# A change to a kernel

A Trainium2 kernel in raw Bass. Each change is traced through the code before it is run; then its result is given, and at the end why.

## The inputs

From the reference program:

~~~python
D_MODEL = 1024
BATCH = 1
SEQ = 1024
DEPTH = 1
HEAD = 64
RMS_EPS = 1e-6
A_WIDTH = D_MODEL
A_HEADS = A_WIDTH // HEAD
DECAY_LORA = 64
ICL_LORA = 64
GATE_LORA = 128
VRES_LORA = 32
A_COLS = 3 * A_WIDTH + DECAY_LORA + ICL_LORA + GATE_LORA
A_SPLITS = (A_WIDTH, 2 * A_WIDTH, 3 * A_WIDTH, 3 * A_WIDTH + DECAY_LORA, 3 * A_WIDTH + DECAY_LORA + ICL_LORA)
GN_EPS = 64e-5
DILATION_GROUPS = ((128, 1), (512, 4), (2048, 16))
B_HEADS_PER_GROUP = 4
B_HEADS = B_HEADS_PER_GROUP * len(DILATION_GROUPS)
B_WIDTH = B_HEADS * HEAD
B_OUT = B_HEADS_PER_GROUP * HEAD
B_COLS = 3 * B_WIDTH
DIL_BLOCK = 128
ROPE_THETA = 10000.0
C_WIDTH = D_MODEL
C_GROUPS = 8
C_CHUNK = 128
C_COLS = 2 * C_WIDTH
LN_EPS = 1e-5
N_BRANCHES = 3
GATE_COLS = N_BRANCHES * D_MODEL
IN_COLS = A_COLS + B_COLS + C_COLS + GATE_COLS
IN_SPLITS = (A_COLS, A_COLS + B_COLS, A_COLS + B_COLS + C_COLS)
N_GROUPS = 4
EXPERTS_PER_GROUP = 8
N_EXPERTS = N_GROUPS * EXPERTS_PER_GROUP
TOP_K = 2
~~~

The reference program's inputs, by name, type and shape:

~~~text
x: float32 [1, 1024, 1024]
norm_mix: float32 [1, 1024]
w_in: float32 [1, 1024, 10752]
mu_a: float32 [1, 3328]
w_decay0: float32 [1, 1024]
w_decay2: float32 [1, 64, 1024]
a0: float32 [1, 1024]
a2: float32 [1, 64, 1024]
g2: float32 [1, 128, 1024]
k_k: float32 [1, 1024]
k_a: float32 [1, 1024]
r_k: float32 [1, 16, 64]
lnx_w: float32 [1, 1024]
lnx_b: float32 [1, 1024]
vres_mu: float32 [0, 32]
vres_w1: float32 [0, 1024, 32]
vres_w2: float32 [0, 32, 1024]
vres_b: float32 [0, 1024]
sgu_ln_w: float32 [1, 1024]
sgu_ln_b: float32 [1, 1024]
sgu_ws: float32 [1, 8, 128, 128]
sgu_bs: float32 [1, 8, 128]
gate_b: float32 [1, 3, 1024]
w_pa: float32 [1, 1024, 1024]
w_pb: float32 [1, 256, 1024]
w_pc: float32 [1, 1024, 1024]
w_out: float32 [1, 1024, 1024]
norm_ffn: float32 [1, 1024]
router_grp: float32 [1, 1024, 4]
router_grp_b: float32 [1, 4]
router_exp: float32 [1, 1024, 32]
router_exp_b: float32 [1, 32]
moe_w1: float32 [1, 32, 1024, 512]
moe_w3: float32 [1, 32, 1024, 512]
moe_w2: float32 [1, 32, 512, 1024]
norm_final: float32 [1024]
~~~

## The kernel

This version passes the check below. Parts that the changes do not touch are left out, as marked.

~~~python
from contextlib import ExitStack
import concourse.bass as bass
from concourse import mybir
import numpy as np
F32 = mybir.dt.float32
I32 = mybir.dt.int32
U32 = mybir.dt.uint32
U8 = mybir.dt.uint8
ALU = mybir.AluOpType
ACT = mybir.ActivationFunctionType
AX = mybir.AxisListType
ds = bass.ds
# ... lines 13 to 20 left out
PAIRS = A_WIDTH // P
CH = 64
# ... lines 23 to 30 left out
LEAD_UNITS = 2
LAST_WINDOW = LEAD_UNITS + 2 * (PAIRS - 1)
WIDE_UNITS = (*range(LEAD_UNITS), LAST_WINDOW, SIDE_UNITS - 1)
# ... lines 34 to 148 left out
    def after(self, name, i=0):
# ... lines 150 to 260 left out
def phase_rwkv(nc, x, table_rows, w_in, w_decay2, a2, g2, cd, hT, table, ident, ya_d, z_channel, z_token, blocks_g, blocks_t, blocks_n, w0, spare_w, w0_in):
    marks = []
    with ExitStack() as ctx:
        k = Kit(nc, "rwkv", ctx, marks)
        J = NCH // 2
        NG = 2
        GJ = J // NG
        M = 2 * J
        GM = M // NG
        one_bd = spare_w[:, 0, :]
# ... lines 271 to 282 left out
        kx, v, icl, pw, pinv, kk, sq, Y, y_out = (
            k.sb(n, [P, T]) for n in ("k", "v", "icl", "pw", "pinv", "kk", "sq", "Y", "y_out"))
        sig, Bh, Kh, cs = pinv, kk, sq, pw
# ... lines 286 to 288 left out
        G = k.sb("G", [P, M, 2, CH])
        Tt = k.sb("Tt", [P, M, CH])
        Nt = k.sb("Nt", [P, M, CH])
        Xf = k.sb("Xf", [P, GM, CH])
        ET = k.sb("ET", [P, 2, GJ, CH])
        RH = k.sb("RH", [P, 2, GJ, CH])
        LY = k.sb("LY", [P, 2, 2, GJ, CH])
        Sf = k.sb("Sf", [P, 2, CH])
# ... lines 297 to 307 left out
        scr = LY[:, :, :, :, :].rearrange("p c y j n -> p (c y j n)")
        pp = k.ps("pp", [P, 8, HALF])
# ... lines 310 to 320 left out
        side_copied = k.sem("side_copied")
        side_dve = k.sem("side_dve")
# ... lines 323 to 336 left out
        PM = sems("pe", "w a v kk rk g var gram turn Z0 X4 T4 N4 X5 N5 UT ER LY S Y")
        PA = sems("act", "k r v sig icl sq P Pinv root yroot yq TT Z0 U LY")
        PV = sems("dve", "kadd kk cs ka kf radd rk2 vadd kmax rp kn kt pl Kh rt at b bt Bh bonus G UP step nb "
                         "Xf T4 N4 N5 diag E RH S0 Sf Y vm vc Yv Yp Yn Yl Yb Yg")
# ... lines 341 to 350 left out
        def units(b):
            return pp[:, b, :].rearrange("p (m n) -> p m n", n=CH)
        def half(ap, h):
            return ap[:, h * HALF:(h + 1) * HALF]
# ... lines 355 to 366 left out
        def side_order(u):
            return SIDE_WIDE if u in WIDE_UNITS else SIDE_NARROW
        def side_product(u, name):
            return SIDE_STEPS * u + side_order(u).index(name)
        def side_bank(u, name):
            if u in WIDE_UNITS:
                return {"M2": 2, "M3": 2, "M5": 4}.get(name, 7)
            return 2 if name == "M3" else 7
        def copied(u, name):
            return 4 * u + ("x", "e1", "e2", "C21").index(name) + 1
        def dve_steps(u):
            return ("S1", "S3", "S2", "S4", "C11", "F", "C22", "C12")
        def summed(u, name):
            return sum(len(dve_steps(i)) for i in range(u)) + dve_steps(u).index(name) + 1
        PAIR_ORDER = ("M2", "M1", "M6", "M7", "M4", "M5", "M3")
# ... lines 382 to 387 stand in the diff
            return 4 * p + ("x", "e1", "e2", "C21").index(name) + 1
        def pair_added(p, name):
            return 3 * p + ("C11", "C22", "C12").index(name) + 1
        def pair_corner(tile, lower):
            return wt[1 - tile][:, HK * lower:HK * lower + HK, :]
        def pair_sum(i):
            return (Tt, Tt, Nt)[i][:, M // 2 * (i % 2):M // 2 * (i % 2) + M // 2, :].rearrange("p m n -> p (m n)").rearrange("p (k n) -> p k n", k=HK)
        def stage_product(p):
            return SIDE_STEPS * (LEAD_UNITS + 2 * p) if p + 1 < PAIRS else SIDE_STEPS * (LAST_WINDOW + 1)
        def stage_unit(p, g):
            return stage_product(p) // SIDE_STEPS + g
        def raw_of(u):
            return flat[:, 0:KT * 2 * P].rearrange("p (k n) -> p k n", k=KT) if u == 1 else side_raw[:, :, :]
        def corner(u, tile, lower):
# ... lines 402 to 419 left out
        def first_loads(sp):
            sp.dma_start(side_raw[:, :, :], weight_columns(w_in, 3 * A_WIDTH, 2 * P)).then_inc(lora_w_in, 16)
            for dst, src in ((one_bd, cd["ones_bd"]), (below[:, :], cd["below"]), (fold, cd["fold"]),
# ... lines 423 to 447 left out
        spare = G[:, :, :, :].rearrange("p m a n -> p (m a n)")
# ... lines 449 to 452 left out
        def _(sp):
# ... lines 454 to 462 left out
            for p in range(PAIRS):
# ... lines 464 to 474 left out
                sp.wait_ge(PV["G"], 4 * p + 4)
                for b in range(2 * BLOCKS):
                    rows, cols = b * GRID, b % BLOCKS * GRID
                    sp.dma_start(blocks_g[b * M:(b + 1) * M, :, :].rearrange("m s t -> s m t"),
                                 G[rows:rows + GRID, :, 0, cols:cols + GRID]).then_inc(diag_out, 16)
# ... lines 480 to 491 left out
                for src, dst in ((blocks_t, Tt), (blocks_n, Nt)):
# ... lines 493 to 503 left out
                for g in range(NG):
                    next_side(stage_unit(p, g) + 1)
# ... lines 506 to 513 left out
        def _(pe):
# ... lines 515 to 518 left out
                return mm
            def across(bank, lhsT, rhs, h):
                return pe.matmul(pp[:, bank, :], lhsT, half(rhs, h), start=True, stop=True)
            for j in range(2):
                lora_down(pe, j, 1, range(KT))
            pe.wait_ge(const_in, 6 * 16)
            B11, B21, B22 = hT[:, 0:HK, 0:HALF], hT[:, HK:KT, 0:HALF], hT[:, HK:KT, HALF:T]
            def factors(u, name):
                s1, s2, s3, s4 = sums_of(u)
                return {"M1": (corner(u, 0, 0), B11), "M2": (corner(u, 0, 1), B21), "M3": (s4, B22), "M4": (corner(u, 1, 1), T4),
                        "M5": (s1, T1), "M6": (s2, T2), "M7": (s3, T3)}[name]
            def ready(u, name):
                wide = u in WIDE_UNITS
                if name == side_order(u)[0]:
                    raw_landed(pe, u)
# ... lines 534 to 540 stand in the diff
                    if u == 0:
                        pe.wait_ge(PA["icl"], 2)
                    if u == 1:
                        pe.wait_ge(side_dve, summed(0, "C12"))
                    if u == LAST_WINDOW:
                        pe.wait_ge(PV["UP"], 8 * PAIRS)
                        pe.wait_ge(PV["G"], 4 * PAIRS)
                if name == "M6":
                    pe.wait_ge(side_dve, summed(u, "S4" if wide else "C11"))
                    if wide:
                        pe.wait_ge(side_copied, copied(u, "x"))
                    if u == 0:
                        pe.wait_ge(tsums, 4)
                if name == "M5" and wide and u == 1:
                    pe.wait_ge(side_dve, summed(0, "C22"))
                if name == "M5" and not wide:
                    pe.wait_ge(side_copied, copied(u, "C21"))
                if name == "M7":
                    pe.wait_ge(side_copied, copied(u, "e1"))
                if name == "M4":
                    pe.wait_ge(side_copied, copied(u, "e2"))
                if name == "M3":
                    pe.wait_ge(side_dve, summed(u, "C11"))
# ... lines 564 to 584 left out
            def side(n):
                for _ in range(n):
                    next(sides)
            def gap(p, g, i):
                if i or g or p + 1 == PAIRS:
                    side(4)
            def paired(p, name):
# ... lines 592 to 615 left out
                    pe.wait_ge(pair_copied, pair_copy(p, "x"))
                if name == "M3":
                    pe.wait_ge(pair_dve, pair_added(p, "C22"))
                fresh = name in ("M2", "M1", "M5")
                for c in range(HK):
                    mm = pe.matmul(pp[:, PAIR_BANK[name], :], left[:, c, :], right[:, c, :], start=fresh and c == 0, stop=c == HK - 1,
                                   skip_group_check=True)
                mm.then_inc(pair_mm, 1)
            def lora_w(p):
                pe.wait_ge(lw_in[0], 16 * p + 16)
                for h in range(2):
                    across(h, lw[:, 0, :], lo[:, 0, :], h).then_inc(PM["w"], 1)
            def lora_a(p):
                pe.wait_ge(lw_in[1], 16 * p + 16)
                for h in range(2):
# ... lines 631 to 641 stand in the diff
                    pe.wait_ge(pair_copied, pair_copy(p, "C21"))
                else:
                    pe.wait_ge(pair_dve, pair_added(p, "C12"))
                project(V_BANK[h], wt[2], h).then_inc(PM["v"], 1)
            def sum_rk(p):
                pe.wait_ge(PV["rk2"], p + 1)
                for h in range(2):
                    pe.wait_ge(PA["v"], 4 * p + 2 * h + 2)
                    across(V_BANK[h], one_bd, rn, h).then_inc(PM["rk"], 1)
            def lora_g(p, banks=(5, 6)):
                pe.wait_ge(lw_in[2], 16 * p + 16)
                if p + 2 < PAIRS:
                    pe.wait_ge(PV["bonus"], 2 * p + 6)
                elif p + 1 < PAIRS:
                    pe.wait_ge(PV["Yg"], 2 * p)
                for h in range(2):
                    across(banks[h], lw[:, 2, :], lo[:, 1, :], h).then_inc(PM["g"], 1)
            def sum_var(p, banks=(0, 1)):
                pe.wait_ge(PA["yq"], p + 1)
                if p + 2 < PAIRS:
                    pe.wait_ge(PA["sig"], 2 * (p + 2) + 2)
                if p + 1 == PAIRS:
                    pe.wait_ge(PV["Yg"], 2 * p)
                for h in range(2):
                    across(banks[h], one_bd, y_out, h).then_inc(PM["var"], 1)
            def grams(p, jj):
# ... lines 668 to 670 left out
                if 4 * p + jj >= 2:
                    pe.wait_ge(PV["UP"], 2 * (4 * p + jj - 1))
                    pe.wait_ge(PV["G"], 4 * p + jj - 1)
                if jj == 0 and p:
                    pe.wait_ge(PV["Y"], 2 * p)
                if jj == 1:
                    pe.wait_ge(side_dve, summed(LEAD_UNITS + 2 * p - 1, "C12"))
                for j in (2 * jj, 2 * jj + 1):
                    for b, x in enumerate((icl, kx)):
                        for h, c2 in ((0, 0), (1, 1), (0, 1), (1, 0)):
                            rows, tok = slice(h * CH, (h + 1) * CH), slice((2 * j + c2) * CH, (2 * j + c2 + 1) * CH)
                            col = (j % 2) * 256 + b * P
                            out = pp[c2 * CH:(c2 + 1) * CH, 2 * (jj % 2) + h, col:col + P]
                            mm = pe.matmul(out.rearrange("p (a t) -> p a t", a=2), x[rows, tok], RA[rows, lo_i:lo_i + 2, tok],
                                           start=True, stop=True)
                mm.then_inc(PM["gram"], 1)
            def turn(p, j):
                if j == 0:
                    pe.wait_ge(PV["Kh"], p + 1)
                    pe.wait_ge(PV["Bh"], p + 1)
                    pe.wait_ge(PV["vadd"], p + 1)
                    if p:
# ... lines 693 to 700 stand in the diff
                    pe.wait_ge(PA["TT"], 8 * p + j - 1)
                for a, x in enumerate((at, Kh, v, Bh)):
                    mm = pe.transpose(pp[:, turn_bank(j), a * P:(a + 1) * P], x[:, j * P:(j + 1) * P], ident[:, :])
                mm.then_inc(PM["turn"], 1)
            def by_half(bank, m, lhsT, rhs, n=CH):
                for c2 in range(2):
                    rows = slice(c2 * CH, (c2 + 1) * CH)
                    mm = pe.matmul(bank[rows, m, 0:n], lhsT[rows], rhs[rows], start=True, stop=True)
                return mm
            def z0(p, g):
                pe.wait_ge(PV["G"], 4 * p + 4)
                pe.wait_ge(PV["vc"], p + 1)
                if g:
                    pe.wait_ge(PA["Z0"], 2 * p + 1)
                else:
                    pe.wait_ge(PV["UP"], 8 * p + 8)
                for m in range(GM):
                    mm = by_half(units(3), m, G[:, g * GM + m, 1, :], TT[:, g * GM + m, 3, :])
                mm.then_inc(PM["Z0"], 1)
            def chunks(p, g):
                n = 2 * p + g
                ms = range(g * GM, (g + 1) * GM)
                if g == 0:
# ... lines 724 to 738 stand in the diff
                pe.wait_ge(PV["Xf"], 2 * n + 1)
                if n:
                    pe.wait_ge(PV["Y"], n)
                    pe.wait_ge(PA["LY"], n)
                for m in ms:
                    mm = by_half(units(1), m % GM, Nt[:, m, :], Xf[:, m % GM, :])
# ... lines 745 to 750 stand in the diff
                gap(p, g, 1)
                pe.wait_ge(PV["T4"], n + 1)
                for m in ms:
                    mm = by_half(units(0), m % GM, G[:, m, 0, :], Tt[:, m, :])
                mm.then_inc(PM["X5"], 1)
                if g == 0 and p:
                    lora_g(p - 1)
                gap(p, g, 2)
                pe.wait_ge(PV["Xf"], 2 * n + 2)
                pe.wait_ge(PV["N4"], n + 1)
                for m in ms:
                    mm = by_half(units(2), m % GM, Xf[:, m % GM, :], Nt[:, m, :])
                mm.then_inc(PM["N5"], 1)
                gap(p, g, 3)
                pe.wait_ge(PV["N5"], n + 1)
                pe.wait_ge(PA["Z0"], 2 * p + 2)
                if n:
                    pe.wait_ge(PV["Sf"], 8 * n)
                for m in ms:
                    wide = pp[:, 3 + m % GM // 4, :].rearrange("p (m n) -> p m n", n=P)
                    mm = by_half(wide, m % 4, Nt[:, m, :], TT[:, m, 0:2, :].rearrange("p a n -> p (a n)"), P)
# ... lines 772 to 774 left out
                for j in range(g * GJ, (g + 1) * GJ):
                    for h, c2 in ((0, 0), (1, 1), (0, 1), (1, 0)):
                        m, rows = mindex(j, h), slice(c2 * CH, (c2 + 1) * CH)
                        col = (j % GJ) * P
                        mm = pe.matmul(pp[h * CH:(h + 1) * CH, c2, col:col + P].rearrange("p (a t) -> p a t", a=2),
                                       TT[rows, m, 1, :], TT[rows, m, 4:6, :], start=True, stop=True)
                mm.then_inc(PM["ER"], 1)
                for y in range(2):
                    for j in range(g * GJ, (g + 1) * GJ):
                        for step in range(2):
                            for h, c2 in ((0, 0), (1, 1), (0, 1), (1, 0)):
                                m, rows = mindex(j, h), slice(c2 * CH, (c2 + 1) * CH)
                                col = y * GJ * CH + (j % GJ) * CH
                                out = pp[h * CH:(h + 1) * CH, 2 + c2, col:col + CH]
                                if y == 0:
                                    pair = ((4, 0), (2, 3))[step]
                                else:
                                    pair = ((0, 5), (3, 6))[step]
                                mm = pe.matmul(out, TT[rows, m, pair[0], :], TT[rows, m, pair[1], :],
                                               start=step == 0, stop=step == 1)
                mm.then_inc(PM["LY"], 1)
                gap(p, g, 5)
                pe.wait_ge(PV["RH"], n + 1)
                pe.wait_ge(PA["LY"], n + 1)
                if g == 0:
                    pe.wait_ge(PV["S0"], p + 1)
                for i in range(2 * GJ):
                    c = 8 * g + i
                    j, c2 = i // 2, i % 2
                    if i or g:
# ... lines 805 to 811 stand in the diff
                        mm = pe.matmul(pp[rows, 1, c2 * 256 + j * CH:c2 * 256 + (j + 1) * CH], Sf[rows, c % 2, :], RH[rows, c2, j, :],
# ... lines 813 to 819 stand in the diff
            pe.wait_ge(lora_dve, 5)
            lora_w(0)
            paired(0, "M7")
            lora_a(0)
            for name in ("M4", "M5"):
                paired(0, name)
            side(4)
            paired(0, "M3")
            project_v(0, 0)
            sum_kk(0)
            project_v(0, 1)
            side(12)
            sum_rk(0)
            side(4 * SIDE_STEPS * LEAD_UNITS - 16)
            for p in range(PAIRS):
# ... lines 835 to 838 left out
                if p + 1 == PAIRS:
                    pe.wait_ge(PA["TT"], 8 * p + 8)
                    side(14)
                if p + 1 < PAIRS:
                    paired(p + 1, "M2")
                    paired(p + 1, "M1")
                    z0(p, 0)
                    paired(p + 1, "M6")
                    lora_w(p + 1)
                    paired(p + 1, "M7")
                    lora_a(p + 1)
                    paired(p + 1, "M4")
                    if p:
                        sum_var(p - 1)
                    paired(p + 1, "M5")
                    z0(p, 1)
                    paired(p + 1, "M3")
# ... lines 856 to 862 stand in the diff
                    side(14)
                    z0(p, 1)
                for g in range(NG):
                    chunks(p, g)
            pe.wait_ge(PV["Y"], 2 * PAIRS)
            lora_g(PAIRS - 1, (0, 3))
            side(4)
            sum_var(PAIRS - 1, (5, 6))
            side(4 * SIDE_STEPS - 4)
        @block.scalar
        def _(act):
            def pair_copy_to(p, name):
                product, dst = {"x": ("M2", half(kx, 0)), "e1": ("M6", half(kx, 1)), "e2": ("M7", half(r_of(p), 1)),
                                "C21": ("M4", half(r_of(p), 0))}[name]
                act.wait_ge(pair_mm, pair_product(p, product))
# ... lines 878 to 883 left out
            for h in range(2):
                for j in range(2):
                    act.wait_ge(lora_mm, 2 * h + j + 1)
                    act.activation(half(lo[:, j, :], h), pp[:, LORA_BANK[h][j], :], ACT.Copy, scale=lom[:, j:j + 1]).then_inc(lora_act, 1)
# ... lines 888 to 892 left out
            def shifted_k(p):
                if p >= 2:
                    act.wait_ge(PV["Y"], 2 * p - 2)
                act.wait_ge(pair_dve, pair_added(p, "C12"))
                act.activation(scr[:, 1:T], kx[:, 0:T - 1], ACT.Copy, scale=column(MU_K, p)).then_inc(PA["k"], 1)
            def shifted_r(p):
                act.wait_ge(PV["kadd"], 2 * p + 2)
                act.wait_ge(pair_dve, pair_added(p, "C22"))
                act.wait_ge(pair_copied, pair_copy(p, "C21"))
                act.activation(scr[:, 1:T], r_of(p)[:, 0:T - 1], ACT.Copy, scale=column(MU_R, p)).then_inc(PA["r"], 1)
            def shifted_v(p, h):
                act.wait_ge(PV["radd"], 2 * p + 2)
                act.wait_ge(PM["v"], 2 * p + h + 1)
                act.activation(half(v, h), pp[:, V_BANK[h], :], ACT.Copy, scale=rest(MU_V, p)).then_inc(PA["v"], 1)
                n = HALF - h
                act.activation(scr[:, h * HALF + 1:h * HALF + 1 + n], pp[:, V_BANK[h], 0:n], ACT.Copy,
                               scale=column(MU_V, p)).then_inc(PA["v"], 1)
            def decay_gate(p):
# ... lines 911 to 913 left out
                for h in range(2):
                    act.wait_ge(PM["w"], 2 * p + h + 1)
                    act.activation(half(sig, h), pp[:, h, :], ACT.Sigmoid, bias=column(W0, p)).then_inc(PA["sig"], 1)
            def rate_gate(p):
                if p:
                    act.wait_ge(PM["gram"], 4 * p)
                for h in range(2):
                    act.wait_ge(PM["a"], 2 * p + h + 1)
                    act.activation(half(icl, h), pp[:, RATE_BANK[h], :], ACT.Sigmoid, bias=column(A0, p)).then_inc(PA["icl"], 1)
            def squares(p):
# ... lines 924 to 926 left out
                act.activation(sq[:, :], kx[:, :], ACT.Square, scale=column(K_K, p)).then_inc(PA["sq"], 1)
# ... lines 928 to 932 left out
            def root(p):
                act.wait_ge(PV["kmax"], 2 * p + 2)
                act.activation(sq[:, :], sq[:, :], ACT.Sqrt).then_inc(PA["root"], 1)
            def yroot(p):
                act.wait_ge(PV["Yv"], p + 1)
# ... lines 938 to 943 left out
            def side_copy(u, name, dst, stored):
# ... lines 945 to 947 left out
                act.activation(side_z[dst][:, :], pp[:, side_bank(u, name), :], ACT.Copy).then_inc(side_copied, 1)
# ... lines 949 to 957 left out
            def store_c11(u):
                act.wait_ge(side_dve, summed(u, "C11"))
                side_store(u, "x", 0, 0)
            def store_c12(u):
                act.wait_ge(side_dve, summed(u, "C12"))
                side_store(u, "e1", 0, 1)
            def store_c22(u):
                act.wait_ge(side_dve, summed(u, "C22"))
                side_store(u, "e2", 1, 1)
            def copy_c21(u):
                side_copy(u, "M4", "x", 2 * u + 1)
                act.wait_ge(side_copied, copied(u, "C21"))
# ... lines 970 to 985 left out
            def side_narrow(u, i):
                if i == 0:
                    side_copy(u, "M2", "x", 2 * u)
                    if u - 1 not in WIDE_UNITS:
                        store_c12(u - 1)
                if i == 2:
                    side_copy(u, "M6", "e1", u)
                    store_c11(u)
                if i == 3:
                    side_copy(u, "M7", "e2", u)
                if i == 4:
                    copy_c21(u)
                if i == 6:
                    store_c22(u)
# ... lines 1000 to 1003 left out
            def z0(p, g):
                act.wait_ge(PM["Z0"], 2 * p + g + 1)
                act.activation(TT[:, g * GM:(g + 1) * GM, 0, :], units(3), ACT.Copy).then_inc(PA["Z0"], 1)
            def chunks(p, g):
                n = 2 * p + g
                u = stage_unit(p, g)
                if g or p + 1 == PAIRS:
                    side_narrow(u, 0)
                for i in range(1, 4):
                    side_narrow(u, i)
                act.wait_ge(PM["UT"], n + 1)
                act.activation(TT[:, g * GM:(g + 1) * GM, 0:2, :].rearrange("p m a n -> p m (a n)"),
                               bank2(3).rearrange("p (m n) -> p m n", n=P), ACT.Copy).then_inc(PA["U"], 1)
                side_narrow(u, 4)
                act.wait_ge(PM["LY"], n + 1)
                if n:
                    act.wait_ge(PV["Y"], n)
                if g == 0 and p + 1 < PAIRS:
                    act.wait_ge(PV["vadd"], p + 2)
# ... lines 1023 to 1028 stand in the diff
            rate_gate(0)
            pair_copy_to(0, "C21")
            side_wide(0, "M1")
            shifted_k(0)
            squares(0)
            shifted_r(0)
            shifted_v(0, 0)
            root(0)
            shifted_v(0, 1)
            decays(0)
            for u in range(LEAD_UNITS):
                for name in SIDE_WIDE[u == 0:]:
                    side_wide(u, name)
            for p in range(PAIRS):
                for j in range(8):
# ... lines 1044 to 1049 left out
                if p + 1 < PAIRS:
                    pair_copy_to(p + 1, "x")
                    z0(p, 0)
                    pair_copy_to(p + 1, "e1")
                    decay_gate(p + 1)
                    pair_copy_to(p + 1, "e2")
                    rate_gate(p + 1)
                    pair_copy_to(p + 1, "C21")
                    if p:
                        yroot(p - 1)
                    z0(p, 1)
                    act.wait_ge(PV["vadd"], p + 1)
                    shifted_k(p + 1)
                    squares(p + 1)
                    shifted_r(p + 1)
# ... lines 1065 to 1074 stand in the diff
                        side_wide(LAST_WINDOW, name)
                    yroot(p - 1)
                    for name in SIDE_WIDE[5:]:
                        side_wide(LAST_WINDOW, name)
                    z0(p, 1)
                for g in range(NG):
                    chunks(p, g)
            ysquare(PAIRS - 1)
            side_wide(SIDE_UNITS - 1, "M1")
            yroot(PAIRS - 1)
            for name in SIDE_WIDE[1:]:
                side_wide(SIDE_UNITS - 1, name)
        @block.gpsimd
        def _(pool):
            def pair_weight_sums(p):
# ... lines 1090 to 1102 left out
            for p in range(PAIRS):
# ... lines 1104 to 1110 left out
                for x in (Tt, Nt):
                    pool.memset(x[:, :, :], 0.0).then_inc(blank, 1)
        @block.vector
        def _(dve):
# ... lines 1115 to 1128 left out
            def pair_add(p, name):
                product, copy, dst = {"C11": ("M1", "x", half(kx, 0)), "C22": ("M5", "e2", half(r_of(p), 1)),
                                      "C12": ("M3", "e1", half(kx, 1))}[name]
# ... lines 1132 to 1141 left out
            def side_step(ins, u, name):
                done[0] += 1
                assert summed(u, name) == done[0], (u, name)
                ins.then_inc(side_dve, 1)
            def side_sums(u, names=("S1", "S3", "S2", "S4")):
# ... lines 1147 to 1151 left out
                for name in names:
                    if name == "S1":
                        side_step(dve.tensor_tensor(s1, corner(u, 1, 0), corner(u, 1, 1), ALU.add), u, "S1")
                        dve.wait_ge(side_dve, summed(u, "S1"))
                    if name == "S3":
                        side_step(dve.tensor_tensor(s3, corner(u, 0, 0), corner(u, 1, 0), ALU.subtract), u, "S3")
                    if name == "S2":
                        side_step(dve.tensor_tensor(s2, s1, corner(u, 0, 0), ALU.subtract), u, "S2")
                        dve.wait_ge(side_dve, summed(u, "S2"))
                    if name == "S4":
                        side_step(dve.tensor_tensor(s4, corner(u, 0, 1), s2, ALU.subtract), u, "S4")
            def side_add(u, name):
                dst, product, after = {"C11": ("x", "M1" if u not in WIDE_UNITS else "M2", "x"), "F": ("e1", "M5", "e1"),
                                       "C22": ("e2", "M5", "e2"), "C12": ("e1", "M3", "e1")}[name]
                dve.wait_ge(side_mm, side_product(u, product) + 1)
                dve.wait_ge(side_copied, copied(u, after))
                if name == "C12":
                    dve.wait_ge(side_dve, summed(u, "F"))
# ... lines 1170 to 1174 left out
            def decay_sums(p):
                dve.wait_ge(PA["sig"], 2 * p + 2)
# ... lines 1177 to 1181 left out
                dve.tensor_tensor_scan(cs[:, :], running[:, :], sig[:, :], 0.0, ALU.mult, ALU.add).then_inc(PV["cs"], 1)
            def rates(p):
                dve.wait_ge(PA["icl"], 2 * p + 2)
# ... lines 1185 to 1187 left out
                dve.tensor_scalar(rn[:, :], icl[:, :], column(K_A, p), rest(K_A, p), ALU.mult, ALU.add).then_inc(PV["ka"], 1)
            def mix_shift(name, mark, dst, col, p):
                dve.wait_ge(PA[name], p + 1)
                dve.tensor_scalar(dst[:, 0:1], dst[:, 0:1], rest(col, p), None, ALU.mult).then_inc(PV[mark], 1)
                dve.scalar_tensor_tensor(out=dst[:, 1:T], in0=dst[:, 1:T], scalar=rest(col, p), in1=scr[:, 1:T],
                                         op0=ALU.mult, op1=ALU.add).then_inc(PV[mark], 1)
            def keys(p):
                mix_shift("k", "kadd", kx, MU_K, p)
                dve.wait_ge(PV["kadd"], 2 * p + 2)
                if p:
                    dve.wait_ge(PM["turn"], 8 * p)
                dve.tensor_scalar(kk[:, :], kx[:, :], column(K_K, p), None, ALU.mult).then_inc(PV["kk"], 1)
                dve.wait_ge(PV["ka"], p + 1)
                dve.wait_ge(PA["sq"], p + 1)
                dve.tensor_tensor(kx[:, :], kx[:, :], rn[:, :], ALU.mult).then_inc(PV["kf"], 1)
            def receive(p):
                mix_shift("r", "radd", r_of(p), MU_R, p)
# ... lines 1205 to 1211 stand in the diff
                dve.scalar_tensor_tensor(out=rn[:, :], in0=r_of(p), scalar=column(R_K, p), in1=kx[:, :],
                                         op0=ALU.mult, op1=ALU.mult).then_inc(PV["rk2"], 1)
            def inverse_norms(p):
                dve.wait_ge(PA["root"], p + 1)
                dve.reciprocal(sq[:, :], sq[:, :]).then_inc(PV["rp"], 1)
            def scaled(p):
                dve.wait_ge(PV["vadd"], p + 1)
                for h in range(2):
                    dve.wait_ge(PM["rk"], 2 * p + h + 1)
                    if p >= 2:
                        dve.wait_ge(PV["Yb"], p - 1)
                    dve.tensor_tensor(half(bonus[p % 2], h), pp[:, V_BANK[h], :], half(v, h), ALU.mult).then_inc(PV["bonus"], 1)
                yield
                last = chunked(pw[:, :])[:, :, CH - 1:CH].to_broadcast([P, NCH, CH])
                dve.wait_ge(PV["rp"], p + 1)
                dve.tensor_tensor(kk[:, :], kk[:, :], sq[:, :], ALU.mult).then_inc(PV["kn"], 1)
# ... lines 1228 to 1239 left out
                dve.scalar_tensor_tensor(out=chunked(at)[:, :, 1:CH], in0=chunked(kk[:, :])[:, :, 1:CH], scalar=-1.0,
                                         in1=chunked(pw[:, :])[:, :, 0:CH - 1], op0=ALU.mult,
                                         op1=ALU.mult).then_inc(PV["at"], 1)
                dve.tensor_scalar(chunked(at)[:, :, 0:1], chunked(kk[:, :])[:, :, 0:1], -1.0, None,
                                  ALU.mult).then_inc(PV["at"], 1)
                yield
                dve.tensor_tensor(icl[:, :], kk[:, :], icl[:, :], ALU.mult).then_inc(PV["b"], 1)
                yield
                dve.wait_ge(PV["b"], p + 1)
                dve.tensor_tensor(icl[:, :], icl[:, :], pinv[:, :], ALU.mult).then_inc(PV["bt"], 1)
# ... lines 1250 to 1252 left out
                dve.tensor_tensor(chunked(Bh[:, :]), chunked(icl[:, :]), last, ALU.mult).then_inc(PV["Bh"], 1)
            def masks(p, jj):
                n = 4 * p + jj
                dve.wait_ge(PM["gram"], n + 1)
                if jj == 0 and p:
# ... lines 1258 to 1260 left out
                    dve.wait_ge(PM["LY"], 2 * p)
# ... lines 1262 to 1265 left out
                ms = slice(4 * jj, 4 * jj + 4)
                strict8 = strict.unsqueeze(1).unsqueeze(1).to_broadcast([P, 4, 2, CH])
                upto8 = upto.unsqueeze(1).to_broadcast([P, 4, CH])
                dve.tensor_tensor(G[:, ms, :, :], both[:, 1 - r_i, :, :, :], strict8, ALU.mult).then_inc(PV["G"], 1)
                for b in range(2):
                    dve.tensor_tensor(TT[:, ms, 5 + b, :], both[:, r_i, :, b, :], upto8, ALU.mult).then_inc(PV["UP"], 1)
# ... lines 1272 to 1296 left out
            def variance(p):
                dve.wait_ge(PM["var"], 2 * p + 2)
                dve.tensor_scalar(y_out[:, :], bank2(0 if p + 1 < PAIRS else 5), 1.0 / HEAD, GN_EPS, ALU.mult, ALU.add).then_inc(PV["Yv"], 1)
# ... lines 1300 to 1307 left out
            def gated(p):
# ... lines 1309 to 1312 left out
                for h in range(2):
                    dve.wait_ge(PM["g"], 2 * p + h + 1)
                    dve.tensor_tensor(half(y_out, h), half(Y, h), pp[:, 5 + h if p + 1 < PAIRS else 3 * h, :], ALU.mult).then_inc(PV["Yg"], 1)
# ... lines 1316 to 1332 left out
            def chunks(p, g, other):
                n = 2 * p + g
                u = stage_unit(p, g)
                ms = slice(g * GM, (g + 1) * GM)
# ... lines 1337 to 1339 left out
                dve.wait_ge(PM["X4"], n + 1)
                if n:
                    dve.wait_ge(PM["N5"], n)
                dve.tensor_tensor(Xf[:, :, :], units(0), over(lfold[:, 0, :], GM), ALU.mult).then_inc(PV["Xf"], 1)
# ... lines 1344 to 1347 left out
                dve.tensor_tensor(Tt[:, ms, :], Tt[:, ms, :], units(1), ALU.add).then_inc(PV["T4"], 1)
                dve.wait_ge(PM["N4"], n + 1)
                dve.tensor_tensor(Nt[:, ms, :], Nt[:, ms, :], units(2), ALU.add).then_inc(PV["N4"], 1)
# ... lines 1351 to 1353 left out
                dve.tensor_tensor(Xf[:, :, :], units(0), over(lfold[:, 1, :], GM), ALU.mult).then_inc(PV["Xf"], 1)
# ... lines 1355 to 1357 left out
                dve.tensor_tensor(Nt[:, ms, :], Nt[:, ms, :], units(2), ALU.add).then_inc(PV["N5"], 1)
# ... lines 1359 to 1361 left out
                ends = plast[p % 2][:, 8 * g:8 * g + 8].rearrange("p (j c) -> p c j", c=2).unsqueeze(3).to_broadcast([P, 2, GJ, CH])
                dve.wait_ge(PV["pl"], p + 1)
                dve.tensor_tensor(ET[:, :, :, :], fold.unsqueeze(1).unsqueeze(1).to_broadcast([P, 2, GJ, CH]), ends,
                                  ALU.mult).then_inc(PV["diag"], 1)
                between(1 + g)
                dve.wait_ge(PM["ER"], n + 1)
                dve.wait_ge(PV["diag"], n + 1)
                both = pp[:, 0:2, :].rearrange("p c (j a n) -> p c j a n", j=GJ, a=2)
                dve.tensor_tensor(ET[:, :, :, :], ET[:, :, :, :], both[:, :, :, 0, :], ALU.add).then_inc(PV["E"], 1)
                toks = r_of(p)[:, g * HALF:(g + 1) * HALF].rearrange("p (j c t) -> p c j t", j=GJ, c=2)
                dve.tensor_tensor(RH[:, :, :, :], both[:, :, :, 1, :], toks, ALU.add).then_inc(PV["RH"], 1)
                if g == 0:
                    dve.memset(Sf[:, 0, :], 0.0).then_inc(PV["S0"], 1)
                dve.wait_ge(PA["LY"], n + 1)
                for i in range(2 * GJ):
# ... lines 1377 to 1383 stand in the diff
                dve.wait_ge(PM["Y"], n + 1)
                if g == 0 and p:
                    dve.wait_ge(PV["Yb"], p)
                    dve.wait_ge(PV["Yg"], 2 * p)
                out = Y[:, g * HALF:(g + 1) * HALF].rearrange("p (j c t) -> p c j t", j=GJ, c=2)
                dve.tensor_tensor(out, pp[:, 1, :].rearrange("p (c j t) -> p c j t", c=2, j=GJ), LY[:, :, 1, :, :],
                                  ALU.add).then_inc(PV["Y"], 1)
                side_add(u, "C12")
            side_sums(0)
            decay_sums(0)
            rates(0)
            pair_add(0, "C22")
            pair_add(0, "C12")
            keys(0)
            receive(0)
# ... lines 1399 to 1408 left out
            side_add(0, "C22")
            next(steps)
            side_add(0, "C12")
# ... lines 1412 to 1414 left out
            for name in ("C11", "F", "C22", "C12"):
                side_add(1, name)
            for p in range(PAIRS):
# ... lines 1418 to 1422 left out
                side_sums(LEAD_UNITS + 2 * p)
                if p + 1 < PAIRS:
# ... lines 1425 to 1430 left out
                    pair_add(p + 1, "C22")
                    pair_add(p + 1, "C12")
# ... lines 1433 to 1438 left out
                else:
# ... lines 1440 to 1444 left out
                    side_add(LAST_WINDOW, "C22")
                    side_add(LAST_WINDOW, "C12")
# ... lines 1447 to 1459 left out
            side_add(SIDE_UNITS - 1, "C22")
            side_add(SIDE_UNITS - 1, "C12")
# ... lines 1462 to 1464 left out
QKV_LAST_READ = {"M1": "M1", "M2": "C11", "M5": "C22", "M6": "E1", "M3": "C12", "M7": "E2", "M4": "C21"}
QKV_BANKS = 6
def phase_qkv(nc, w_in, w_pc, w0, w0_in, z_u, z_v, ws, bs, ln_w, ln_b, cd, hT, ident, QK, VS, yC, y_extra, rows):
    with ExitStack() as ctx:
# ... lines 1469 to 1483 left out
        pp = k.ps("pp", [P, 8, HALF])
# ... lines 1485 to 1535 left out
        def _(dve):
# ... lines 1537 to 1607 left out
            for q in range(UNITS_QK):
# ... lines 1609 to 1625 left out
                op(dve.tensor_tensor(QK[:, b, columns(1)], QK[:, b, columns(0)], bank(q, "M5"), ALU.add), f"C22{q}")
                after(f"F{q}")
                op(dve.tensor_tensor(QK[:, a, columns(1)], QK[:, a, columns(1)], bank(q, "M3"), ALU.add), f"C12{q}")
                after(f"C22{q}")
# ... lines 1630 to 1641 left out
        def _(sp):
# ... lines 1643 to 1663 left out
            for q in range(UNITS_QK):
                sp.wait_ge(sums, marks[f"C12{q}"])
# ... lines 1666 to 1670 left out
                elif q + 2 == UNITS_QK:
# ... lines 1672 to 1811 left out
def phase_attend(nc, cd, scratch, z_gate, w_pc, ya_d, QK, VS, ident, table, yA, yB, yC, mT, w_pa, w_pb, wp0, wp0_in, w0_in):
    with ExitStack() as ctx:
# ... lines 1814 to 1831 left out
        pp = k.ps("pp", [P, 8, HALF])
# ... lines 1833 to 1841 left out
        S = k.sem("scores")
        PT = k.sem("turned")
        PV = k.sem("weighted")
# ... lines 1845 to 1914 left out
        def _(pe):
            def quarters():
                for n in range(2 * KT):
                    kt, h = n // 2, n % 2
                    for quarter in range(4):
                        if quarter == 0:
                            if h == 0 and kt:
                                pe.wait_ge(wp_in[kt % 2], 16 * ((kt + 1) // 2))
                            elif h == 0:
# ... lines 1924 to 1936 left out
            for r in range(ROUNDS):
                for u, n, group, j, windows, blk in pair(r):
# ... lines 1939 to 1941 left out
                    for pr in range(2):
                        for wi, kk in enumerate(keys(group, j, pr, windows, blk)):
                            for hf in range(2):
                                rows = slice(hf * HEAD, (hf + 1) * HEAD)
                                mm = pe.matmul(score_tile(u, 2 * pr + hf, wi), q[u][rows, pr, :],
                                               kk[rows].rearrange("p a r l -> p (a r l)"), start=True, stop=True)
# ... lines 1948 to 2080 left out
LAST_READ = {"M1": "C11", "M5": "C22", "M2": "C11", "M6": "E1", "M3": "C12", "M7": "E2", "PB0": "multPB0", "PB1": "multPB1", "M4": "C21",
             "PB2": "multPB2", "PB3": "multPB3"}
def phase_merge(nc, z_gates, w_pa, w_pb, yA, yB, table, mT, w_out, wo, wo_in, wp0, wp0_in, spare):
    with ExitStack() as ctx:
# ... lines 2085 to 2093 left out
        pp = k.ps("pp", [P, 8, HALF])
# ... lines 2095 to 2113 left out
        def _(dve):
# ... lines 2115 to 2160 left out
            for q in range(Q):
# ... lines 2162 to 2181 left out
                op(dve.tensor_tensor(m1[u], e3[u], bank(q, "M5"), ALU.add), f"C22{q}")
                after(f"F{q}")
                op(dve.tensor_tensor(e1[u], e1[u], bank(q, "M3"), ALU.add), f"C12{q}")
                after(f"C22{q}")
                gated(m1[u], b, 1, 0, f"C22{q}")
                after(f"C12{q}")
                gated(e1[u], a, 1, 0, f"C12{q}")
# ... lines 2189 to 2278 left out
def phase_out(nc, x, wr_g, wr_e, rb_g, rb_e, norm_ffn, cd, mT, wo, wo_in, free, ident, x2_d, h2_d, nf,
              slot_u, wts, unit_i, extra_i, tok_u, moe):
    with ExitStack() as ctx:
# ... lines 2282 to 2321 left out
        pp = k.ps("pp", [P, 8, HALF])
# ... lines 2323 to 2347 left out
        def wide(ap, shape):
            return ap.to_broadcast(shape)
        @block.vector
        def _(dve):
# ... lines 2352 to 2358 left out
            def choose(t):
# ... lines 2360 to 2366 left out
                link(dve.tensor_tensor(em[:, t, :].rearrange("p (g e) -> p g e", g=4),
                                       LG[:, t, 8:40].rearrange("p (g e) -> p g e", g=4),
                                       wide(goh[:, t, :].unsqueeze(2), [P, 4, 8]), ALU.add))
# ... lines 2370 to 2421 left out
            link(dve.tensor_tensor(cnt[:, :, :], wide(exc[:, :].unsqueeze(2), [P, E, 8]),
                                   wide(cst["thresholds"][:, :].unsqueeze(1), [P, E, 8]), ALU.is_gt))
# ... lines 2424 to 2431 left out
            link(dve.tensor_tensor(ov[:, :, :], pos, wide(cap[:, :].unsqueeze(1), [P, NT, E]), ALU.is_ge))
            link(dve.tensor_tensor(ov[:, :, :], ov[:, :, :], wide(over[:, 3:4, :], [P, NT, E]), ALU.mult))
            link(dve.tensor_tensor(sl[:, :, :], pos, wide(base[:, :].unsqueeze(1), [P, NT, E]), ALU.add))
            link(dve.tensor_tensor(sl[:, :, :], sl[:, :, :], ov[:, :, :], ALU.add))
            link(dve.scalar_tensor_tensor(out=ov[:, :, :], in0=pos, scalar=float(SLOTS), in1=wide(shift[:, :].unsqueeze(1), [P, NT, E]),
# ... lines 2437 to 2444 left out
            link(dve.tensor_tensor(flat_ramp, wide(slots.unsqueeze(2), shape), wide(cst["block_start"][:, :].unsqueeze(1), shape), ALU.is_ge), "ramp")
# ... lines 2446 to 2451 left out
            link(dve.tensor_tensor(ex[:, :, 0:4], LG[:, :, 0:4], wide(g8[:, :, 0:1], [P, NT, 4]), ALU.subtract))
# ... lines 2453 to 2592 left out
def phase_experts(nc, moe, w_d, h2_d, y_d, x2_d, x2, nf, ident, tok_u, unit_i, extra_i, slot_u, wts, norm_final, out, spare):
    with ExitStack() as ctx:
# ... lines 2595 to 2603 left out
        pp = k.ps("pp", [P, 8, HALF])
# ... lines 2605 to 2609 left out
        silu_s, copied = (k.sem(n) for n in ("silu_s", "copied"))
# ... lines 2611 to 2617 left out
        M = k.steps("more_pe", ["turn", "w1", "w3", "w2"])
# ... lines 2619 to 2621 left out
        nf_in, spread, summed, added, squares, mean, roots, rstd, scaled, stored = (
            k.sem(f"last_{n}") for n in ("nf_in", "spread", "summed", "added", "squares", "mean", "roots", "rstd", "scaled", "stored"))
# ... lines 2624 to 2709 left out
        def _(pe):
# ... lines 2711 to 2734 left out
            def lower(n):
                landed(pe, "w2", n)
                pe.wait_ge(hidT_s, n + 1)
                if n:
                    pe.wait_ge(copied, n)
# ... lines 2740 to 2768 left out
            pe.wait_ge(copied, N)
# ... lines 2770 to 2797 left out
            for i, t in enumerate(PE_TILES):
# ... lines 2799 to 2803 left out
                mm.then_inc(summed, 1)
        @block.scalar
        def _(act):
            for n in range(N + 1):
# ... lines 2808 to 2812 left out
                if n:
# ... lines 2814 to 2817 left out
                    act.activation(yo[u][:, :], bank2(6), ACT.Copy).then_inc(copied, 1)
                    act.wait_ge(copied, m + 1)
# ... lines 2820 to 2834 left out
            for t in range(NT):
                if t in PE_TILES:
                    act.wait_ge(summed, PE_TILES.index(t) + 1)
# ... lines 2838 to 2999 left out
~~~

## The check

Each version is built for the chip and then run in the instruction-level simulator with its race detector on. The run must end, and the outputs must be finite and agree with the reference within bounds. A version can fail by a data race, a semaphore race, a deadlock, NaN or inf, wrong values, a read of memory that it has not written, or a refusal by the build. The simulator fills memory that was never written with NaN and refuses most reads of bytes that still belong to an earlier tile.

## Change 1, to the kernel above

~~~diff
--- before.py
+++ after.py
@@ -382,6 +382,10 @@
         PAIR_BANK = {"M2": 5, "M5": 5, "M3": 5, "M1": 6, "M6": 6, "M7": 6, "M4": 6}
         V_BANK = (6, 5)
         RATE_BANK = (2, 4)
+        def key_bank(p):
+            return RATE_BANK if p else (0, 1)
+        def early(p, g):
+            return g == 1 and p + 2 < PAIRS
         def pair_product(p, name):
             return len(PAIR_ORDER) * p + PAIR_ORDER.index(name) + 1
         def pair_copy(p, name):
@@ -534,7 +538,7 @@
                     if u and u - 1 in WIDE_UNITS:
                         pe.wait_ge(side_copied, copied(u - 1, "C21"))
                     elif u:
-                        pe.wait_ge(side_dve, summed(u - 1, "C12"))
+                        pe.wait_ge(side_dve, summed(u - 1, "C12" if wide else "C22"))
                 if name == "M1" and not wide:
                     pe.wait_ge(side_copied, copied(u, "x"))
                 if name == "M2" and wide:
@@ -631,11 +635,9 @@
                     across(RATE_BANK[h], lw[:, 1, :], lo[:, 0, :], h).then_inc(PM["a"], 1)
             def sum_kk(p):
                 pe.wait_ge(PA["sq"], p + 1)
-                pe.wait_ge(PA["sig"], 2 * p + 2)
-                if p >= 2:
-                    pe.wait_ge(PV["Yv"], p - 1)
+                pe.wait_ge(PA["icl" if p else "sig"], 2 * p + 2)
                 for h in range(2):
-                    across(h, one_bd, sq, h).then_inc(PM["kk"], 1)
+                    across(key_bank(p)[h], one_bd, sq, h).then_inc(PM["kk"], 1)
             def project_v(p, h):
                 pe.wait_ge(wt_in[2], 16 * p + 16)
                 if h == 0:
@@ -693,8 +695,10 @@
                         pe.wait_ge(PV["Sf"], NCH * p)
                 if p + j == 0:
                     pe.wait_ge(side_dve, summed(LEAD_UNITS - 1, "C22"))
-                if j == 1 and p:
-                    pe.wait_ge(side_dve, summed(LEAD_UNITS + 2 * p - 1, "C12"))
+                if j == 1 and p and early(p - 1, 1):
+                    pe.wait_ge(side_copied, copied(LEAD_UNITS + 2 * p, "x"))
+                elif j == 1 and p:
+                    pe.wait_ge(side_dve, summed(LEAD_UNITS + 2 * p - 1, "C22"))
                 elif j == 1:
                     pe.wait_ge(side_copied, copied(LEAD_UNITS - 1, "C21"))
                 if j >= 2:
@@ -724,15 +728,12 @@
                     pe.wait_ge(inv_in, 16 * 4 * BLOCKS * (p + 1))
                     pe.wait_ge(PV["UP"], 8 * p + 8)
                     if p + 1 < PAIRS:
-                        pe.wait_ge(PV["kmax"], 2 * p + 4)
-                        pe.wait_ge(PA["icl"], 2 * p + 4)
-                    else:
+                        pe.wait_ge(PA["sig"], 2 * p + 4)
+                    if p:
                         pe.wait_ge(PV["Yv"], p)
-                else:
-                    pe.wait_ge(PV["Sf"], 8 * n)
-                for m in ms:
-                    mm = by_half(units(0), m % GM, G[:, m, 0, :], Tt[:, m, :])
-                mm.then_inc(PM["X4"], 1)
+                    for m in ms:
+                        mm = by_half(units(0), m % GM, G[:, m, 0, :], Tt[:, m, :])
+                    mm.then_inc(PM["X4"], 1)
                 if g == 0 and p + 1 < PAIRS:
                     sum_rk(p + 1)
                 gap(p, g, 0)
@@ -745,6 +746,10 @@
                 mm.then_inc(PM["T4"], 1)
                 if p + 1 == PAIRS and g == 0:
                     pe.wait_ge(side_dve, summed(LAST_WINDOW, "C12"))
+                if p + 1 < PAIRS and g == 0:
+                    pe.wait_ge(PV["kmax"], 2 * p + 4)
+                if g:
+                    pe.wait_ge(side_dve, summed(stage_unit(p, 0), "C12"))
                 for m in ms:
                     mm = by_half(units(2), m % GM, Xf[:, m % GM, :], Nt[:, m, :])
                 mm.then_inc(PM["N4"], 1)
@@ -805,7 +810,7 @@
                         pe.wait_ge(PV["Sf"], NCH * p + c)
                     for h in range(2):
                         rows = slice(h * CH, (h + 1) * CH)
-                        mm = pe.matmul(pp[rows, 4 if c2 == 0 else 0, 0:CH], ET[rows, c2, j, :], Sf[rows, c % 2, :], start=True, stop=True)
+                        mm = pe.matmul(pp[rows, 4, c2 * CH:(c2 + 1) * CH], ET[rows, c2, j, :], Sf[rows, c % 2, :], start=True, stop=True)
                     mm.then_inc(PM["S"], 1)
                     for h in range(2):
                         rows = slice(h * CH, (h + 1) * CH)
@@ -813,7 +818,12 @@
                                        start=True, stop=True)
                     if i + 1 == 2 * GJ:
                         mm.then_inc(PM["Y"], 1)
-                    side((i + 1) // 2 - i // 2)
+                    if g == 0 and i % 2 == 0:
+                        for m in (GM + i, GM + i + 1):
+                            mm = by_half(units(0), m % GM, G[:, m, 0, :], Tt[:, m, :])
+                        if i + 2 == 2 * GJ:
+                            mm.then_inc(PM["X4"], 1)
+                    side(1 if early(p, g) or i % 2 else 0)
             for name in ("M2", "M1", "M6"):
                 paired(0, name)
             pe.wait_ge(lora_act, 6)
@@ -856,7 +866,8 @@
                     project_v(p + 1, 0)
                     sum_kk(p + 1)
                     project_v(p + 1, 1)
-                    side(4)
+                    if p == 0:
+                        side(4)
                 else:
                     z0(p, 0)
                     sum_var(p - 1)
@@ -1023,6 +1034,8 @@
                 act.activation(LY[:, :, :, :, :].rearrange("p c y j n -> p (c y j n)"), bank2(2), ACT.Copy).then_inc(PA["LY"], 1)
                 side_narrow(u, 5)
                 side_narrow(u, 6)
+                if early(p, g):
+                    side_narrow(u + 1, 0)
             pair_copy_to(0, "e1")
             decay_gate(0)
             pair_copy_to(0, "e2")
@@ -1065,10 +1078,11 @@
                     act.wait_ge(PM["turn"], 8 * p + 8)
                     act.wait_ge(PV["bonus"], 2 * p + 2)
                     shifted_v(p + 1, 0)
+                    shifted_v(p + 1, 1)
                     root(p + 1)
-                    shifted_v(p + 1, 1)
                     decays(p + 1)
-                    side_narrow(stage_unit(p, 0), 0)
+                    if p == 0:
+                        side_narrow(stage_unit(p, 0), 0)
                 else:
                     z0(p, 0)
                     for name in SIDE_WIDE[3:5]:
@@ -1205,7 +1219,7 @@
             def norms(p):
                 for h in range(2):
                     dve.wait_ge(PM["kk"], 2 * p + h + 1)
-                    dve.tensor_scalar(half(sq, h), pp[:, h, :], 1e-24, None, ALU.max).then_inc(PV["kmax"], 1)
+                    dve.tensor_scalar(half(sq, h), pp[:, key_bank(p)[h], :], 1e-24, None, ALU.max).then_inc(PV["kmax"], 1)
             def bonus_weights(p):
                 dve.wait_ge(PV["radd"], 2 * p + 2)
                 dve.wait_ge(PV["kf"], p + 1)
@@ -1377,7 +1391,7 @@
                     c = 8 * g + i
                     j, c2 = i // 2, i % 2
                     dve.wait_ge(PM["S"], NCH * p + c + 1)
-                    dve.tensor_tensor(Sf[:, (c + 1) % 2, :], pp[:, 4 if c2 == 0 else 0, 0:CH], LY[:, c2, 0, j, :],
+                    dve.tensor_tensor(Sf[:, (c + 1) % 2, :], pp[:, 4, c2 * CH:(c2 + 1) * CH], LY[:, c2, 0, j, :],
                                       ALU.add).then_inc(PV["Sf"], 1)
                     if i in (1, 3):
                         side_add(u, "F" if i == 1 else "C22")
~~~

### Trace

1. Hunks in order.
   - `key_bank(p)`: banks (0, 1) for pair 0, (2, 4) after. `early(p, g)`: g == 1 and p + 2 < PAIRS (8), so p = 0..5.
   - `ready`: a narrow unit's first product waits for the previous unit's C22 instead of C12.
   - `sum_kk`: waits icl for p > 0, drops Yv, writes `key_bank`.
   - `turn` j = 1: waits copied(x) of unit 2+2p if early, else C22.
   - `chunks` head: X4 is computed there only for g = 0, and waits sig and Yv.
   - N4: waits kmax (g = 0) or C12 of the g = 0 unit.
   - State step: both c2 products go to bank 4, columns 0..63 and 64..127. X4 of g = 1 is issued inside the g = 0 state loop. `side` pacing changes.
   - `side(4)` after project_v only for p = 0.
   - ACT: `side_narrow(u+1, 0)` when early; shifted_v(1) before root; the narrow-0 call only for p = 0.
   - DVE: `norms` and the Sf add follow the new banks.

2. Side pacing. SIDE_STEPS is 7, since a unit has seven products, and each product takes four `side` ticks: a unit is 28 ticks. In the old version, gaps 0, 1, 2, 3, 5 are shown, plus perhaps 4 in the left-out lines 772 to 774. For g = 0 and p + 1 < PAIRS, gap 0 is skipped but `side(4)` preceded it. The old state loop gives (i+1)//2 - i//2, which is 1 at odd i: 4 ticks over 8 steps. Six gaps × 4 = 24, plus 4 = 28, so gap 4 exists.

   New version, p = 0: `side(4)`, then g = 0 gaps 1..5 = 20, loop 4, total 28. For g = 1, gaps 24, loop 8 (early) = 32, one product ahead. p = 1: no `side(4)`, g = 0 gives 20 + 4 = 24, so unit 4 ends level. This continues to p = 5 (early). At p = 6, g = 0 gives 24 and completes unit 14; g = 1 is not early: 24 + 4 = 28, unit 15 complete. p = 7: `side(14)` twice, then the units as before. The totals balance.

3. ACT side. For early pairs, `side_narrow(u+1, 0)` runs at the end of chunks(p, 1), with u = 3 + 2p, so u + 1 = 4 + 2p = stage_unit(p+1, 0). For p = 0 the remaining call covers unit 2; p = 1..6 are covered by early 0..5. p = 7 uses LAST_WINDOW. Each unit gets step 0 exactly once. It also contains `store_c12(u - 1)`, which waits for C12 of unit u, issued by DVE at the end of chunks(p, 1). PE gives M2 of the next unit in the last loop ticks, after M3 of the previous one. DVE's C12 needs M3 and PM["Y"], neither of which needs ACT beyond LY. No cycle there.

4. Does M2 of the next unit have its sums and weights? The order for narrow units is presumably M2 first with M1 second; M2 uses `corner(u, 0, 1)` and B21, raw data only. `raw_landed(pe, u)` waits for a DMA; `next_side(stage_unit(p, g) + 1)` is issued in the loop of p. Its guarding waits are left out. If it waits on side products or sums of unit u - 1 only, the load can land before M2. The raw-buffer reuse waits are not printed.

5. Banks of narrow units: M3 in bank 2, all others in bank 7. So M2 of unit u+1 in bank 7 must follow the last reader of bank 7 in unit u. The C11 and C22 adds read bank 7 (M1, M5), F reads M5; C12 reads bank 2. Waiting C22 is right if no later bank-7 product precedes M3. The narrow order ends with M3, as the `side_narrow` indices (M2 0, M6 2, M7 3, M4 4) and the DVE's final C12 imply; M5 precedes it and C22 is its last DVE read. Does the dve_steps order put C22 after C11 and F? Yes. C21's copy reads bank 7 at M4, and M5 waits copied C21. Bank 7 is clear.

6. Bank 2 afterwards. M3 sits in bank 2 until C12. Who next writes bank 2? Previously M2 of the next unit waited C12, so everything later on PE was covered.
   - N4 of g = 1: the new wait is C12 of stage_unit(p, 0). Closed.
   - LY, N5 of the same chunk come after N4. Closed.
   - After g = 1: grams(p+1, 1) banks 2 and 3 wait C12 of unit 2+2(p+1)-1. grams(p+1, 0): bank 2*(0) + h = 0, 1. So jj = 1 first touches bank 2.
   - Pair work before that: RATE_BANK (2, 4) for lora_a runs after grams. Closed.

   M3 itself is written in bank 2 in the last tick group, during the state loop or gap 5. LY of the same chunk sits in bank 2 and ACT's copy is awaited by `pe.wait_ge(PA["LY"], n + 1)` after gap 5. For p = 1..6, g = 0, the stream is one product ahead: M3 (seventh) would then be issued as ticks 25..28. At p = 1, g = 0 starts at tick 4; gap 1 covers 5-8, up to gap 5 ticks 21-24, loop 25-28. M3 stays in the loop. For g = 1 early: gaps 0..5 issue ticks 1..24, loop 25..32, so M3 in the first four steps and M2 in the last four. M3 waits for C11 of u, and its bank was drained by LY. Closed.

7. DVE order for M2 in the early loop. M2's first tick comes at i = 4, waiting on C22 of u. DVE issues C22 at `i in (1, 3)`, i == 3, after Sf of i = 3, which needs PM["S"] of step 3, already issued. F waits M5 (sixth product, gap 5). No deadlock. M3 at ticks i = 0..3 needs C11, emitted earlier. C12 follows Y. Unit u's C12 in e1 is DVE and unrelated to M2.

8. `turn` j = 1 for p with early(p-1, 1): waits copied(2+2p, "x"), the ACT read of M2. Which bank? The wait protects bank 7 if turn_bank(1) is 7. ACT does this copy at the end of the previous chunks. For p = 7, early(6, 1) is false: waits C22 of unit 15. The bank-7 reads end there. For p = 1..6 covered. M1 of the next unit into bank 7 afterwards, in gap 1, must follow ACT's TT copies of the turns: z0 and Z0 waits, and PA["Z0"] imply earlier ACT work in queue order; z0 g = 1 waits PA["Z0"] 2p+1, issued after the eight TT copies on ACT. Completion of ACT's FIFO ops is behind that increment. UT also depends on Z0. Closed for gap 1, since z0(p, 1) precedes it on PE.

   Previously M2, the first into bank 7, came at `side(4)`, after the same z0(p, 1). Same cover.

9. sum_kk for p ≥ 1 into banks 2 and 4. It waits PA["icl"] 2p+2, so lora_a's rate bank reads are over. sum_kk(p+1) sits between project_v(0) and (1). Other users of bank 4 then: narrow units only 7 and 2. z0 uses bank 3. Wide M5 in bank 4 and M2, M3 in 2 belong to units 0, 1 and LAST_WINDOW, before or after. Next writer of 2: N4 g = 0 waits kmax 2p+4; T4 writes bank 1. Bank 4: UT writes 3 and 4 after N4. M3 in bank 2 is later. Is any bank 2 product between? For p = 0, `side(4)` is M2 of narrow unit 2, bank 7. Closed.

   kmax for p = 0: key_bank(0) is (0, 1), sig waited; the old X4 wait on kmax now stands for p+1 only; for pair 0, banks 0, 1 are next written by grams(0, 0). Its cover: Kh/at work is after kmax on DVE, and grams reads icl after `bt`, produced by DVE after kn (rp after root after kmax). The grams lead waits are left out, but unchanged.

10. Head of chunks g = 0: X4 in bank 0. Last bank-0 users: lora_w(p+1), read by sig: waited 2p+4. sum_var(p-1), read by Yv: waited p. The Yv wait for sum_var(p-1): variance(p-1) is its p-th. Does DVE reach Yv before it needs X4? DVE variance runs somewhere before chunks or in `other`; the earlier code waited Yv only at p + 1 == PAIRS and through sum_kk(p+1), with p+1 ≥ 2: Yv p. Identical value, and earlier on PE. No new cycle. Bank 1 also serves sum_var's second half; Yv covers both, sig both halves. lora_g(p-1) writes 5 and 6. Closed.

11. Bank 0 and X4 for g = 1 in the g = 0 loop. At i = 0, 2, 4, 6 m = 8,9; 10,11; 12,13; 14,15: GM is 8, all eight units. Bank 0 was last written by ER, read by DVE E and RH. PE waits PV["RH"] n+1 before the loop; RH follows E in DVE's FIFO, each semaphore at completion. State no longer uses bank 0. Closed. X4 is incremented at i = 6, so PM["X4"] counts n+1 per chunk: 2p+1 at head, 2p+2 in loop. DVE of chunk 1 writes Xf after it. Tt for g = 1 loaded: inv_in waits the full 4·BLOCKS(p+1) at g = 0. DVE modifies Tt only for ms of its g. Closed.

12. The dropped `else` wait Sf 8n for g = 1: it ordered bank 0's state reads before X4, now unneeded. PE's bank 1 T4 waits Y n. N5 etc. have Sf 8n before UT into 3 and 4, protecting the last bank-4 state read. ER g = 1 writes bank 0 after Xf reads; X5 needs Xf 2n+1 via T4. Closed.

13. Bank 4 state sharing. Step i writes columns of c2 while DVE reads the other columns for step i-1? PE waits `PV["Sf"], NCH * p + c` for i or g, so step c's product is issued only after Sf add c finished reading. Sf is its operand anyway. At i = 0, g = 0 (c = 0): S0 awaited; bank 4 was UT, which ACT copies (PA["U"]); LY's matmuls and PA["LY"] follow that on ACT. At g = 1, i = 0: Sf 8n waited. No DVE read meets a PE write in bank 4. Has-written: start=True on disjoint columns, no open group. The Y product in bank 1 starts and stops itself.

    After the last step, next bank-4 user: turns or lora_a of p+2. `turn` j = 0 waits Sf NCH·p. Closed. Bank 0 grams(p+1, 0) follows ER/RH and Xf reads: X4/X5 reads precede RH on DVE. Closed.

14. ACT order change: shifted_v(p+1, 1) before root. shifted_v(1) needs PM["v"] 2(p+1)+2; PE project_v(1) follows sum_kk, which needs sq and icl, both ACT-earlier. sum_rk needs PA v. root needs kmax, DVE after kk. DVE's vadd needs v marks; whether norms precede vadd on DVE, neither waits root, so no cycle appears. project_v(1) into bank 5 waits C12 of pair; printed, DVE-early. scr use: both v halves write disjoint columns, after radd.

15. sum_kk's dropped sig wait: banks 0, 1 no longer used. Dropped kmax/icl wait at X4: icl is covered through sum_kk's own wait. sq overwritten by `norms` after both kk? Half 0's max writes half(sq,0) after PM kk first, as before. Sum_kk p+1 reading sq is unaffected.

16. Weighing. The riskiest new access is M2 of the next unit in bank 7 while M3 still sits in bank 2; C22 closes bank 7, and the C12 waits before N4 (g = 1) and grams jj = 1 close bank 2. For N4 at g = 0, bank 2's M3 of the previous pair was covered by grams. Remaining doubt lies in the unprinted raw-buffer loads and stores of the early unit. The copy to side_z "x" waits its store through `side_copy`. The forecast is a pass.

Verdict before the run: it passes the check (chance of passing: 77 in 100).

### Result

The version passed the check. It also gave the right result on a Trainium2 chip.

## Why change 1 passed

A near version failed with a data race:

~~~text
PsumBankConflict: PSUM bank conflict (core 0): PE WRITE(rwkv_pp) and the earlier DVE READ(rwkv_pp) both use PSUM bank 2, partitions 0-31, and nothing orders them: the earlier instruction is DVE instruction #1109 and engine PE is only synchronized with DVE instructions through #1108.
Prior Instruction I-11103 : DVE TensorTensor wait:S[rwkv_side_dve]>=150 out=[dt.float32@rwkv_side_ze1_set:[[512, 128], [1, 512]]] in=[dt.float32@rwkv_side_ze1_set:[[512, 128], [1, 512]], dt.float32@rwkv_pp_set+1024:[[4096, 128], [1, 512]]] op=AluOpType.add  update:S[rwkv_side_dve]++1
[cut]
~~~

From that version to this one:

~~~diff
--- before.py
+++ after.py
@@ -539,5 +539,5 @@
                         pe.wait_ge(side_copied, copied(u - 1, "C21"))
                     elif u:
-                        pe.wait_ge(side_dve, summed(u - 1, "C22"))
+                        pe.wait_ge(side_dve, summed(u - 1, "C12" if wide else "C22"))
                 if name == "M1" and not wide:
                     pe.wait_ge(side_copied, copied(u, "x"))
@@ -749,4 +749,6 @@
                 if p + 1 < PAIRS and g == 0:
                     pe.wait_ge(PV["kmax"], 2 * p + 4)
+                if g:
+                    pe.wait_ge(side_dve, summed(stage_unit(p, 0), "C12"))
                 for m in ms:
                     mm = by_half(units(2), m % GM, Xf[:, m % GM, :], Nt[:, m, :])
~~~

The easiest place to break is bank 2 after the last state loop. The unit at risk is `SIDE_UNITS - 1`, the last wide unit. For wide units `side_bank` puts M2 and M3 in bank 2. The unit before it is narrow, and its M3 also lies in bank 2 until DVE's C12 has read it.

The change weakens the wait before a narrow unit's first product to C22. That covers bank 7 only, which is enough for M2 of a narrow unit. `summed(u - 1, "C12" if wide else "C22")` keeps the full wait for wide units.

The near version waited for C22 always. Its message names a TensorTensor add with `rwkv_side_dve >= 150`, reading `rwkv_pp` at +1024, which is bank 2 (512 columns per bank). `side_add` waits for F before C12, and 8u + 6 = 150 gives u = 18, `stage_unit(7, 1)`. So the reader is C12 of unit 18.

Among PE's printed waits ahead of the last wide unit's M2, the one that reaches furthest along DVE's order is `pe.wait_ge(PV["Y"], 2 * PAIRS)`. DVE adds Y just before C12, which fits #1108 and #1109. The PE write is cut from the message, but the code leaves only M2 of the last wide unit: `lora_g` and `sum_var` write banks 0, 3, 5 and 6 there, and that unit's M3 waits for its own C11, a later DVE step. The repair's other hunk, before N4, waits for `stage_unit(p, 0)`, at most unit 17, so it cannot order this read. LAST_WINDOW is shielded anyway: grams waits for C12 of unit 15.

The rule is the message's: a PE write and a DVE read of one bank need an order. The Trainium skill's page "PSUM — Partial Sum Buffer" says that TensorE and VectorE on one bank and quadrant at once raise a collision error.

The trace in hindsight. The forecast was right. Steps 5 to 8 decided it, and they hold for narrow units, but the trace missed the spot where the near version broke.

Step 9 is false: "Wide M5 in bank 4 and M2, M3 in 2 belong to units 0, 1 and LAST_WINDOW". WIDE_UNITS also holds `SIDE_UNITS - 1`, so there are four wide units. Steps 6 and 16 likewise close bank 2 without that unit, and no step tests the `if wide` choice.

Step 4 rested on unprinted load waits, step 8 on an unprinted `turn_bank`, and steps 3 to 5 inferred the narrow order from ACT's indices. The pass raises no fault on the raw-buffer loads and stores of the early unit in the simulated run; the chip run gave the right result too.

To carry over. When a wait is weakened to an earlier step because one kind of unit needs only that bank, list every kind of unit that passes through the same wait, the last one included, and check which banks its later products write.
